# An adaptively modulated decoder layer with convolution, gated heads and feed-forward

A Trainium2 kernel in Tile, and a series of changes to it. Each change is traced through the code, then its result is given.

The kernel runs one decoder layer on 512 tokens of width 1024: a modulated norm, a gated convolution branch, four gated heads, an output mix and a feed-forward block. TensorE forms the fp32 weight products from three passes over `hi` and `lo` halves, while ScalarE, VectorE and GpSimd split operands, apply the convolutions and gather the norm sums. The feed-forward loop of 22 iterations keeps its split results in `af` and `asum`, and seven-product sums over `w_down`, staged through the DRAM tiles in `spill`, give the last projection. SBUF tiles rotate through tagged pools such as `slots`, `wpool`, `raws`, `cvs` and `adas`, and PSUM banks through the tags `mm`, `at` and `cv`. Tracked reads and writes order the engines, a buffer passes on when every access to its old tile is done, and `behind` and `in_order` add order on single engines.

## The inputs

The reference program's inputs, by name, type and shape:

~~~text
x: float32 [1, 512, 1024]
c: float32 [1, 1024]
ada_w: float32 [1, 1024, 6144]
ada_b: float32 [1, 6144]
mix_pre_g: float32 [1, 1024]
mix_post_g: float32 [1, 1024]
w_in: float32 [1, 1024, 6152]
qk_conv_w: float32 [1, 4, 2048]
qk_conv_b: float32 [1, 2048]
igate_b: float32 [1, 4]
fgate_b: float32 [1, 4]
ml_norm_g: float32 [1, 1024]
cv_dw_w: float32 [1, 31, 1024]
cv_dw_b: float32 [1, 1024]
cv_ln_g: float32 [1, 1024]
cv_ln_b: float32 [1, 1024]
w_out: float32 [1, 2048, 1024]
ffn_pre_g: float32 [1, 1024]
ffn_post_g: float32 [1, 1024]
ffn_up: float32 [1, 1024, 5632]
ffn_conv_w: float32 [1, 3, 5632]
ffn_conv_b: float32 [1, 5632]
ffn_down: float32 [1, 2816, 1024]
~~~

## The kernel

This version passes the check below. Parts that the changes do not touch are left out, as marked.

~~~python
from contextlib import ExitStack, contextmanager
import numpy as np
import concourse.bass as bass
import concourse.tile as tile
from concourse import mybir
from concourse._compat import with_exitstack
from concourse.masks import make_identity
F32 = mybir.dt.float32
F32R = mybir.dt.float32r
BF16 = mybir.dt.bfloat16
AF = mybir.ActivationFunctionType
ALU = mybir.AluOpType
PSUM = bass.MemoryType.PSUM
P = 128
D = 1024
T = 512
KT = D // P
NT = T // P
H = 4
DH = 256
DFF = 2816
NF = DFF // P
CK = 31
LATER = 100000
EPS = 1e-6
SLOTS = 44
ADAS = 2
SIDE = 5
WARM = (3, 8, 8, 2, 10)
CVS = 4
WSLOTS = 20
RAWS = 2
VEC = {}
# ... lines 34 to 41 left out
NVEC = _n
MIX = [*range(6), *range(8, 14), 6, 7, 14, 15]
@with_exitstack
def decoder_layer(ctx, tc, w_glu0, x, c, adaT, vecs, w_glu, w_qko, w_v0, w_v, w_out, w_up, w_down, out):
    nc = tc.nc
    V, S, G, PE = nc.vector, nc.scalar, nc.gpsimd, nc.tensor
    const = ctx.enter_context(tc.tile_pool(name="const", bufs=1))
    slots = ctx.enter_context(tc.tile_pool(name="slots", bufs=SLOTS))
    wpool = ctx.enter_context(tc.tile_pool(name="wpool", bufs=WSLOTS))
    raws = ctx.enter_context(tc.tile_pool(name="raws", bufs=RAWS))
    upool = ctx.enter_context(tc.tile_pool(name="upool", bufs=1))
    dram = ctx.enter_context(tc.tile_pool(name="dram", bufs=1, space=bass.MemoryType.DRAM))
    adas = ctx.enter_context(tc.tile_pool(name="adas", bufs=ADAS))
    small = ctx.enter_context(tc.tile_pool(name="small", bufs=6))
    psum = ctx.enter_context(tc.tile_pool(name="psum", bufs=1, space=PSUM))
    early_pool = tc.tile_pool(name="early", bufs=2)
    early_raws = early_pool.__enter__()
    @contextmanager
    def in_order():
        traced = nc.cur_bb.bb.instructions
        first = traced[-1]
        yield
        a = next(i for i in reversed(range(len(traced))) if traced[i] is first) + 1
        last = {}
        for ins in traced[a:]:
            if ins.engine in (V.engine, S.engine, G.engine):
                if ins.engine in last:
                    tc.add_manual_dep(ins, last[ins.engine].name, mybir.DependencyInfo(mybir.DependencyClass.NoSync, mybir.DependencyReason.DATA),
                                      reason="program order")
                last[ins.engine] = ins
    def slot(name, dt=F32):
        return slots.tile([P, T], dt, tag="t", name=name)
    def mmbank(name):
        return psum.tile([P, T], F32, tag="mm", bufs=4, name=name)
    def atbank(name):
        return psum.tile([P, T], F32, tag="at", bufs=2, name=name)
    cspool = tc.tile_pool(name="cspool", bufs=1, space=PSUM)
    cps = cspool.__enter__().tile([P, D], F32, name="cps")
    cvpool = []
    def cvbank(name):
        return cvpool[0].tile([P, T], F32, tag="cv", name=name)
    ident = const.tile([P, P], F32, name="ident")
    make_identity(nc, ident)
    ones = const.tile([P, P], F32, name="ones")
    V.memset(ones, 1.0)
    tri = const.tile([P, P], F32, name="tri")
    G.affine_select(out=tri, in_=ones, pattern=[[1, P]], compare_op=ALU.is_ge, fill=0.0, base=0, channel_multiplier=-1)
    cmask = const.tile([P, P], F32, name="cmask")
    V.memset(cmask, 0.0)
    G.affine_select(out=cmask, in_=cmask, pattern=[[1, P]], compare_op=ALU.is_ge, fill=1e30, base=0, channel_multiplier=-1)
    zero = const.tile([P, 1], F32, name="zero")
    V.memset(zero, 0.0)
    mhalf = const.tile([P, NT], F32, name="mhalf")
    V.memset(mhalf, -0.5)
    vec = const.tile([P, NVEC], F32, name="vec")
    cb = const.tile([P, D], F32, name="cb")
    crow = slots.tile([P, T], F32, tag="t", name="crow"), slots.tile([P, T], F32, tag="t", name="crow")
    for hf in range(2):
        nc.sync.dma_start(crow[hf][:1, :], c[hf * T : (hf + 1) * T].rearrange("(a n) -> a n", a=1))
    xn = [[slot(f"xn{tt}_{hf}") for hf in range(2)] for tt in range(NT)]
    def x_load(tts):
        for tt in tts:
            for hf in range(2):
                (nc.scalar if hf else nc.sync).dma_start(xn[tt][hf], x[tt * P : (tt + 1) * P, hf * T : (hf + 1) * T])
    x_load(range(2))
    FIRST = VEC["mix_pre_g"][1]
    def vcol(name, i):
        a = VEC[name][0] + i
        return vec[:, a : a + 1]
    def vcols(name, i, n):
        a = VEC[name][0] + i
        return vec[:, a : a + n]
    first_silu = const.tile([P, 1], F32, name="first_silu")
# ... lines 115 to 119 left out
    mod = const.tile([P, 48], F32, name="mod")
    spare = []
    cvw = const.tile([P, CK * KT], F32, name="cvw")
    ghalf = const.tile([P, KT], F32, name="ghalf")
    def ada_block(i, behind):
        if i % 6 < 4 and 24 <= i < 40:
            r = spare[0][:, 2 * (i % 6) : 2 * (i % 6) + 2, :].rearrange("p j t -> p (j t)")
        else:
            r = adas.tile([P, D], F32, tag="ada", name=f"ada_{i}")
        nc.scalar.dma_start(r, adaT[i // 2][:, (i % 2) * D : (i % 2 + 1) * D])
        junk = small.tile([P, D], BF16, tag="junk", bufs=1, name=f"junk_{i}")
        t = V.scalar_tensor_tensor(out=junk, in0=r, scalar=1.0, in1=cb, op0=ALU.mult, op1=ALU.mult, accum_out=mod[:, i : i + 1])
        tc.add_manual_dep(t.ins, behind.ins.name, mybir.DependencyInfo(mybir.DependencyClass.NoSync, mybir.DependencyReason.DATA),
                          reason="order on VectorE")
    def ada_done(a, b):
        V.tensor_tensor(out=mod[:, a:b], in0=mod[:, a:b], in1=vcols("ada_b", a, b - a), op=ALU.add)
    def w_split(src, name, pool=None, tag="w", eng=None):
        n = src.shape[1]
        pool = pool or wpool
        hi = pool.tile([P, T], F32R, tag=tag, name=f"{name}h")
        lo = pool.tile([P, T], F32R, tag=tag, name=f"{name}l")
        S.activation(hi[:, :n], src, AF.Copy)
        (eng or G).tensor_tensor(out=lo[:, :n], in0=src, in1=hi[:, :n].bitcast(F32), op=ALU.subtract)
        return hi, lo
    def w_load(view, name, pool=None, tag="w"):
        n = view.shape[1]
        r = raws.tile([P, 2048], F32, tag="raw", name=name)
        nc.sync.dma_start(r[:, :n], view)
        return [w_split(r[:, a : min(a + T, n)], f"{name}_{a}", pool, tag) for a in range(0, n, T)]
    def blk(pieces, b):
        hi, lo = pieces[b // 4]
        a = (b % 4) * P
        return hi[:, a : a + P], lo[:, a : a + P]
    def mm3(ps, a, b, start, stop, again=False):
        for i, (l, r) in enumerate(((a[0], b[0]), (a[0], b[1]), (a[1], b[0]))):
            PE.matmul(ps, l, r, start=start and i == 0, stop=stop and i == 2, skip_group_check=again)
    def colsum(acc, n, name):
        ps = atbank(name)
        for i in range(n // P):
            PE.matmul(ps[:, i : i + 1], acc[:, i * P : (i + 1) * P], ones[:, :1], start=True, stop=True)
        return ps
    def bcast(col, n, name, bank=atbank):
        ps = bank(name)
        for i in range(n // P):
            PE.matmul(ps[:, i * P : (i + 1) * P], col[:, i : i + 1].to_broadcast([P, P]), ident, start=True, stop=True)
        return ps
    def rms_bcast(ps, n, scale, name, bank=atbank):
        m = n // P
        t = small.tile([P, NT], F32, tag="rt", name=f"{name}_t")
        V.tensor_scalar(out=t[:, :m], in0=ps[:, :m], scalar1=scale, scalar2=EPS, op0=ALU.mult, op1=ALU.add)
        r = small.tile([P, NT], F32, tag="rr", name=f"{name}_r")
        G.tensor_tensor(out=r[:, :m], in0=t[:, :m], in1=mhalf[:, :m], op=ALU.pow)
        return bcast(r, n, f"{name}_b", bank)
    def rms_factor(acc, n, scale, name):
        return rms_bcast(colsum(acc, n, f"{name}_s"), n, scale, name)
    RD = float(D) ** 0.5
    first = []
    def first_load(k):
        r = (raws if k % 4 < 2 else early_raws).tile([P, 2048], F32, tag="raw", name=f"ada{k}")
        for i in range(2):
            nc.sync.dma_start(r[:, i * D : (i + 1) * D], adaT[k][:, i * D : (i + 1) * D])
        first.append(r)
    first_load(0)
    nc.sync.dma_start(vec[:, :FIRST], vecs[:, :FIRST])
    def turn_x(j, tt):
        PE.transpose(xT_ps[j][:, tt * P : (tt + 1) * P], xn[tt][j // NT][:, j % NT * P : (j % NT + 1) * P], ident)
    xT_ps = [mmbank(f"xT{j}") if j % 6 < 4 else atbank(f"xT{j}") for j in range(KT)]
    def x_scale(tt, xs):
        for hf in range(2):
            if hf or tt == NT - 1:
                S.activation(xn[tt][hf], xn[tt][hf], AF.Identity, scale=xs[:, 1:])
            else:
                V.tensor_scalar(out=xn[tt][hf], in0=xn[tt][hf], scalar1=xs[:, 1:], scalar2=None, op0=ALU.mult)
            for i in range(NT if hf == 0 else 2):
                turn_x(NT * hf + i, tt)
    def keep_busy(n, j=5):
        for _ in range(n):
            PE.transpose(xT_ps[j][:, 3 * P :], ident, ident)
# ... lines 198 to 202 left out
    for tt in range(NT):
        xsq = small.tile([P, 2], F32, tag="adap", name=f"xsq{tt}")
        V.scalar_tensor_tensor(out=xjunks[1], in0=xn[tt][1], scalar=1.0, in1=xn[tt][1], op0=ALU.mult, op1=ALU.mult, accum_out=xsq[:, 1:])
        S.activation(xjunks[0], xn[tt][0], AF.Square, accum_out=xsq[:, :1])
        xs = small.tile([P, 2], F32, tag="gsk", name=f"xs{tt}")
# ... lines 208 to 217 left out
    bp1 = const.tile([P, KT], F32, name="bp1")
    G.tensor_scalar(out=bp1, in0=vcols("ada_b", 0, 2 * KT).rearrange("p (j two) -> p j two", two=2)[:, :, 0], scalar1=1.0, scalar2=None,
                    op0=ALU.add)
    g32 = const.tile([P, KT], F32, name="g32")
# ... lines 222 to 228 left out
    def x_out(j, eng):
        if eng is S:
            S.activation(xr[j], xT_ps[j], AF.Copy)
        else:
            V.tensor_copy(xr[j], xT_ps[j])
    def u_tiles(name):
        hi = upool.tile([P, KT, T], F32R, tag="uh", name=f"{name}h")
        lo = upool.tile([P, KT, T], F32R, tag="ul", name=f"{name}l")
        return hi, lo, [(hi[:, j, :], lo[:, j, :]) for j in range(KT)]
    _, _, u = u_tiles("u")
    def make_u(j, src, n, gs, sh, rb, hi, lo, name):
        t = slots.tile([P, T], F32, tag="t", name=f"{name}t")[:, :n]
        V.scalar_tensor_tensor(out=t, in0=src, scalar=gs, in1=rb, op0=ALU.mult, op1=ALU.mult)
        S.activation(hi, t, AF.Identity, bias=sh)
        V.scalar_tensor_tensor(out=lo, in0=t, scalar=sh, in1=hi.bitcast(F32), op0=ALU.add, op1=ALU.subtract)
# ... lines 244 to 246 left out
    def glu_weights(i):
        glu_w[i] = w_load(w_glu[i], f"wglu{i}")
    banks0 = [mmbank(f"glu{i}") if i < 4 else atbank(f"glu{i}") for i in range(G0)]
    def part_sum(k, i):
        if i == 0:
            parts[k] = small.tile([P, 2], F32, tag="adap", name=f"adap{k}"), small.tile([P, 2], F32, tag="gsk", name=f"gsk{k}")
        part = parts[k][0]
        junk = small.tile([P, D], BF16, tag="junk", bufs=1, name=f"junk{k}_{i}")
        V.scalar_tensor_tensor(out=junk, in0=first[k][:, i * D : (i + 1) * D], scalar=1.0, in1=cps, op0=ALU.mult, op1=ALU.mult,
                               accum_out=part[:, i : i + 1])
    def part_gains(k):
        part, gsk = parts[k]
        V.tensor_scalar(out=gsk[:, :1], in0=part[:, :1], scalar1=bp1[:, k : k + 1], scalar2=g32[:, k : k + 1], op0=ALU.add, op1=ALU.mult)
        V.tensor_scalar(out=gsk[:, 1:], in0=part[:, 1:], scalar1=vcol("ada_b", 2 * k + 1), scalar2=None, op0=ALU.add)
    parts = {}
    rows0 = {}
    def w_rows(k):
        rows0[k] = adas.tile([P, D], F32, tag="ada", name=f"wglu0_{k}")
        nc.sync.dma_start(rows0[k][:, : G0 * P], w_glu0[k])
    def w_part(k, a, n):
        wk.append(w_split(rows0[k][:, a : a + n], f"wglu0_{k}_{a}"))
    def glu_pass(ps, i, p):
        a, b = ((0, 0), (1, 0), (0, 1))[p]
        PE.matmul(ps, blk(wk, i)[a], u[k][b], start=k == 0 and p == 0, stop=k == KT - 1 and p == 1)
    for k in range(KT):
# ... lines 272 to 279 left out
        if k == 2:
            nc.sync.dma_start(vec[:, FIRST:], vecs[:, FIRST:])
        hi, lo = u[k]
        if k == 0:
# ... lines 284 to 292 left out
            w_part(k, T, (G0 - 4) * P)
            V.tensor_scalar(out=xr[0], in0=xT_ps[0], scalar1=sc, scalar2=sh, op0=ALU.mult, op1=ALU.add)
            for j, eng in ((6, S), (4, V), (7, S), (5, S)):
                x_out(j, eng)
            G.tensor_tensor(out=lo, in0=xr[k], in1=hi.bitcast(F32), op=ALU.subtract)
            for i, p in ((0, 0), (1, 0), (0, 1), (2, 0), (1, 1), (3, 0), (2, 1), (4, 0), (3, 1), (5, 0), (4, 1), (5, 1)):
                glu_pass(banks0[i], i, p)
            for i, ps in enumerate(banks0):
                glu_pass(ps, i, 2)
        else:
            w_part(k, 0, T)
            w_part(k, T, (G0 - 4) * P)
# ... lines 305 to 307 left out
            sc, sh = parts[k][1][:, :1], parts[k][1][:, 1:]
            S.activation(hi, xr[k], AF.Identity, scale=sc, bias=sh)
            S.activation(xr[k], xr[k], AF.Identity, scale=sc, bias=sh)
            (V if k == KT - 1 else G).tensor_tensor(out=lo, in0=xr[k], in1=hi.bitcast(F32), op=ALU.subtract)
            if k < KT - 1:
                for p in range(3):
                    for i, ps in enumerate(banks0):
                        glu_pass(ps, i, p)
            else:
                for i, ps in enumerate(banks0):
                    glu_pass(ps, i, 0)
# ... lines 319 to 330 left out
    early_pool.__exit__(None, None, None)
    vpool = ctx.enter_context(tc.tile_pool(name="vpool", bufs=2))
    cvs = ctx.enter_context(tc.tile_pool(name="cvs", bufs=CVS))
    cvpool.append(ctx.enter_context(tc.tile_pool(name="cvpool", bufs=2, space=PSUM)))
    cvx = [None] * KT
    def glu_gate(i):
        t = slot(f"gt{i}")
        S.activation(t, glu_ps[i, 1], AF.Tanh, scale=0.5)
        V.scalar_tensor_tensor(out=t, in0=t, scalar=1.0, in1=glu_ps[i, 0], op0=ALU.add, op1=ALU.mult)
        cvx[i] = t
    def proj(ps, pieces, off):
        for k in range(KT):
            mm3(ps, blk(pieces, off + k), u[k], k == 0, k == KT - 1)
# ... lines 344 to 353 left out
    gz = const.tile([P, NT, 2 * H], F32, name="gz")
    GB = 2 * H
    def make_v(h):
        n = DH + (0 if h else GB)
        wv = []
        for q in range(0, KT, 4):
            r = raws.tile([P, 2048], F32, tag="raw", name=f"wv{h}_{q}")
            nc.sync.dma_start(r[:, : 4 * n], w_v[h - 1, q // 4] if h else w_v0[q // 4])
            if h:
                for i in range(2):
                    hi, lo = w_split(r[:, i * 2 * n : (i + 1) * 2 * n], f"wv{h}_{q + i}")
                    wv += [(hi[:, :n], lo[:, :n]), (hi[:, n:], lo[:, n:])]
            else:
                wv += [tuple(w[:, :n] for w in w_split(r[:, i * n : (i + 1) * n], f"wv{h}_{q + i}")) for i in range(4)]
        va = vpool.tile([P, 2 * T + 8], F32, tag="vh", name=f"v{h}").rearrange("p (c n) -> p c n", c=NT)
# ... lines 369 to 380 left out
    def conv4(ps, i, name):
        t = slot(f"{name}c")
        w = lambda tap: vcol("qk_conv_w", tap * 16 + i)
        S.activation(t, ps, AF.Identity, bias=vcol("qk_conv_b", i), scale=w(3))
        for d in range(1, 4):
            last_e[0] = V.scalar_tensor_tensor(out=t[:, d:], in0=ps[:, : T - d], scalar=w(3 - d), in1=t[:, d:], op0=ALU.mult, op1=ALU.add)
        S.activation(t, t, AF.Silu)
        return t
    hy = [None] * (2 * KT)
    heads = {}
    def head_load(h):
        pieces = []
        for part in range(3):
            pieces += w_load(w_qko[3 * h + part], f"wqko{h}_{part}")
        heads[h] = (pieces, [], [], [])
    def head_proj(h, i):
# ... lines 397 to 400 left out
        if i < 2:
            qs.append(conv4(ps, e, f"q{h}_{i}"))
        elif i < 4:
            ks.append(conv4(ps, 8 + e, f"k{h}_{i}"))
        else:
            t = slot(f"so{h}_{i}")
            S.activation(t, ps, AF.Tanh, scale=0.5)
            so.append(t)
    last_lo = [None]
    last_e = [None]
    def attention(h):
# ... lines 412 to 420 left out
        ssq = small.tile([P, NT], F32, tag="ssq", name=f"ssq{h}")
        dm = small.tile([P, NT], F32, tag="dm", name=f"dm{h}")
        hn = [slot(f"hn{h}_{i}") for i in range(2)]
        for tt in range(NT):
# ... lines 425 to 428 left out
            junk = small.tile([P, DH], BF16, tag="junk2", bufs=2, name=f"junko{h}_{tt}")
# ... lines 430 to 435 left out
        rd = small.tile([P, NT], F32, tag="rd", name=f"rd{h}")
        fac = small.tile([P, NT], F32, tag="fac", name=f"fac{h}")
# ... lines 438 to 461 left out
    def g16(name):
        return const.tile([P, NT, H], F32, name=name)
# ... lines 464 to 468 left out
    S.activation(fl, fu, AF.Ln)
    V.reciprocal(fr, fu)
    V.scalar_tensor_tensor(out=fa, in0=fu, scalar=-1.0, in1=fe, op0=ALU.add, op1=ALU.subtract)
    V.tensor_tensor(out=fr, in0=fr, in1=fa, op=ALU.mult)
    V.tensor_tensor(out=fl, in0=fl, in1=fr, op=ALU.subtract)
    V.scalar_tensor_tensor(out=lf, in0=fpre, scalar=0.0, in1=fl, op0=ALU.min, op1=ALU.subtract)
    OFF = [0, 512, 896, 1152]
    NS = [T - cc * P for cc in range(NT)]
    PLACE = [(0, 0), (1, 0), (2, 0), (1, 384)]
    def head_tiles(name, dt, three=None):
        three = three or [slots.tile([P, T], dt, tag="t", name=f"{name}{i}") for i in range(3)]
        return [three[s][:, a : a + n] for (s, a), n in zip(PLACE, NS)]
    E = [None] * H
    LO = 32
    Mhl = const.tile([P, T], F32R, name="Mhl")
    G.memset(Mhl.bitcast(F32), 0.0)
    pick = const.tile([P, H], F32R, name="pick")
# ... lines 486 to 488 left out
    def make_E(h):
        mb = atbank(f"Mb{h}")
        PE.matmul(mb, pick[:, h : h + 1].to_broadcast([P, P]), Mhl, start=True, stop=True)
        md = slot(f"Md{h}")
        V.tensor_tensor(out=md.rearrange("p (t m) -> p t m", t=NT), in0=mb.rearrange("p (t m) -> p t m", t=NT),
                        in1=cmask[:, None, :].to_broadcast([P, NT, P]), op=ALU.add)
        E[h] = head_tiles(f"E{h}", F32)
        for cc in range(NT):
            b = ga[:, cc, h : h + 1]
            S.activation(E[h][cc][:, :P], md[:, cc * P : (cc + 1) * P], AF.Exp, bias=b, scale=-1.0)
            if cc < NT - 1:
                S.activation(E[h][cc][:, P:], mb[:, (cc + 1) * P :], AF.Exp, bias=b, scale=-1.0)
# ... lines 501 to 505 left out
    for d in range(NT):
        PE.matmul(fv[:, d:, :], ones if d else tri, lf[:, : NT - d, :], start=d == 0, stop=d == NT - 1)
    Fc, ga = g16("Fc"), g16("ga")
    V.tensor_copy(Fc, fv)
# ... lines 510 to 513 left out
    for tt in range(NT):
        PE.transpose(aps[:H, tt * P : (tt + 1) * P], ga[:, tt, :], ident)
    Mr = slot("Mr")[:H, :]
    V.tensor_tensor_scan(out=Mr, data0=aps[:H, :], data1=zero[:H, :].to_broadcast([H, T]), initial=0.0, op0=ALU.max, op1=ALU.max)
    S.activation(Mhl[:H, :], Mr, AF.Copy)
# ... lines 519 to 529 left out
    RD = float(D) ** 0.5
    gains = const.tile([P, 4 * KT], F32, name="gains")
    rows_d = [dram.tile([D], F32, tag=f"row{i}", name=f"row_d{i}") for i in range(4)]
    def send_rows(a, n, queue=nc.scalar):
        ps = mmbank(f"gT{a}") if a == KT else atbank(f"gT{a}")
        PE.transpose(ps[:n, :P], gains[:, a : a + n], ident)
        t = slot(f"gTs{a}")[:, :P]
        V.tensor_copy(t[:n, :], ps[:n, :P])
        for i in range(n // KT):
            queue.dma_start(rows_d[a // KT + i].rearrange("(j p) -> j p", p=P), t[i * KT : (i + 1) * KT, :])
    def row(i, make, name, queue=nc.scalar):
        rows = make(name) if make is not cvtile else [make(f"{name}r{hf}") for hf in range(2)]
        for hf, r in enumerate(rows):
            queue.dma_start(r, rows_d[i][hf * T : (hf + 1) * T].partition_broadcast(P))
        return rows
    def gain(i, first, g):
        V.scalar_tensor_tensor(out=gains[:, i * KT : (i + 1) * KT], in0=mod[:, first : first + KT], scalar=RD, in1=vcols(g, 0, KT),
                               op0=ALU.mult, op1=ALU.mult)
    x1_d = [[dram.tile([P, T], F32, tag=f"x1d{tt}_{hf}", name=f"x1d{tt}_{hf}") for hf in range(2)] for tt in range(NT)]
    def cvtile(name):
        return cvs.tile([P, T], F32, tag="cvs", name=name)
    def sq_sum(src, col, name):
        junk = small.tile([P, T], BF16, tag="junk", bufs=1, name=f"{name}junk")
        S.activation(junk, src, AF.Square, accum_out=col)
    last_factor = [None]
    def token_factor(sq, name):
        t = small.tile([P, 1], F32, tag="tt", name=f"{name}t")
        last_factor[0] = V.tensor_scalar(out=t, in0=sq[:, :1], scalar1=sq[:, 1:2], scalar2=D * EPS, op0=ALU.add, op1=ALU.add)
        r = small.tile([P, 1], F32, tag="tr", name=f"{name}r")
        G.tensor_tensor(out=r, in0=t, in1=mhalf[:, :1], op=ALU.pow)
        return r
    def tok(tt):
        return slice(tt * P, (tt + 1) * P)
    KA = 8
    sc2 = mod[:, 24:40].rearrange("p (j two) -> p j two", two=2)
    msq = const.tile([P, 2 * NT], F32, name="msq")
    def wo_rows(hf, g):
        return w_load(w_out[hf, g], f"wo{hf}_{g}")
    mixa = [mmbank(f"mixa{tt}") for tt in range(NT)]
    def mix_first(n):
        if n % 4 == 0:
            wo[0] = wo_rows(0, n // 4)
        k = MIX[n]
        for tt, ps in enumerate(mixa):
            mm3(ps, (hy[k][0][:, tok(tt)], hy[k][1][:, tok(tt)]), wo[0][n % 4], n == 0, n == 2 * KT - 1)
    ys = [None] * KT
    ysum = const.tile([P, T], F32, name="ysum")
    ysq = const.tile([P, T], F32, name="ysq")
    def behind(ins, anchor):
        tc.add_manual_dep(ins.ins, anchor.ins.name, mybir.DependencyInfo(mybir.DependencyClass.NoSync, mybir.DependencyReason.DATA),
                          reason="order on an engine")
    def conv_tile(j, every=CK):
        cp = cvbank(f"cv{j}")
        w = lambda tap: cvw[:, tap * KT + j : tap * KT + j + 1]
        S.activation(cp, cvx[j], AF.Identity, bias=vcol("cv_dw_b", j), scale=w(CK - 1))
        side = None
        for d in range(1, SIDE + 1):
            t = cvs.tile([P, T], F32, tag="cvs", name=f"cs{j}_{d}")
            if d == 1:
                V.memset(t[:, :d], 0.0)
            S.activation(t[:, d:], cvx[j][:, : T - d], AF.Copy, scale=w(CK - 1 - d))
            if side is not None:
                G.tensor_tensor(out=side[:, d:], in0=side[:, d:], in1=t[:, d:], op=ALU.add)
            else:
                side = t
        for n, d in enumerate(range(SIDE + 1, CK)):
# ... lines 596 to 601 left out
        S.activation(y, cp, AF.Copy)
        if side is not None:
            G.tensor_tensor(out=y, in0=y, in1=side, op=ALU.add)
        ys[j] = y
# ... lines 606 to 614 left out
    FREE = 5
# ... lines 616 to 620 left out
    def taps():
        for j in range(FREE, KT):
            yield from conv_tile(j, 5)
            yield
    paced = taps()
    def pace():
        tc.cur_priority += LATER
        next(paced, None)
        tc.cur_priority -= LATER
    def norm_mean():
        tot = cvbank("ytot")
        PE.matmul(tot, ones, ysum, start=True, stop=True)
        dm = cvtile("ydm")
        V.scalar_tensor_tensor(out=dm, in0=tot, scalar=-1.0 / P, in1=ysum, op0=ALU.mult, op1=ALU.add)
        S.activation(dm, dm, AF.Square, scale=KT**-0.5)
        V.tensor_tensor(out=ysq, in0=ysq, in1=dm, op=ALU.add)
        for j in range(KT):
            V.scalar_tensor_tensor(out=ys[j], in0=tot, scalar=-1.0 / D, in1=ys[j], op0=ALU.mult, op1=ALU.add)
    yr = []
    def norm_sums():
        yr.append(colsum(ysq, T, "ry_s"))
    def norm_rows():
        yb = rms_bcast(yr[0], T, 1.0 / D, "ry", cvbank)
        for j in range(KT):
            V.tensor_tensor(out=ys[j], in0=ys[j], in1=yb, op=ALU.mult)
            S.activation(ys[j], ys[j], AF.Silu, bias=vcol("cv_ln_b", j), scale=vcol("cv_ln_g", j))
            hi, lo = slot(f"yh{j}", F32R), slot(f"yl{j}", F32R)
            S.activation(hi, ys[j], AF.Copy)
            V.tensor_tensor(out=lo, in0=ys[j], in1=hi.bitcast(F32), op=ALU.subtract)
            hy[KT + j] = (hi, lo)
    for h in range(H - 1):
# ... lines 652 to 684 left out
        if h < H - 2:
            turns = steps
        else:
            for _ in steps:
                pass
# ... lines 690 to 720 left out
    spare.append(upool.tile([P, KT, T], F32, tag="ul", name="spare"))
    for i in range(24, 40):
        ada_block(i, last_lo[0])
    ada_done(24, 40)
    for n in range(10, 2 * KT):
        mix_first(n)
        if n == 10:
            send_rows(0, KT)
    mg = [slot(f"mg{tt}") for tt in range(NT)]
    x1 = [[slot(f"x1_{tt}_{hf}") for hf in range(2)] for tt in range(NT)]
    wide1 = vpool.tile([P, 2 * T + 8], F32, tag="vh", name="g1r")
    g1r = row(0, lambda n: [wide1[:, :T], wide1[:, T : 2 * T]], "g1")
    for tt in range(NT):
        for hf in range(2):
            nc.scalar.dma_start(x1[tt][hf], x[tok(tt), hf * T : (hf + 1) * T])
    for tt, ps in enumerate(mixa):
        V.tensor_tensor(out=mg[tt], in0=ps, in1=g1r[0], op=ALU.mult)
        sq_sum(ps, msq[:, 2 * tt : 2 * tt + 1], f"mixa{tt}")
    banks = [atbank(f"mixb{tt}") if tt < 2 else cvbank(f"mixb{tt}") for tt in range(NT)]
    for n_, k in enumerate(MIX[:KA]):
        if n_ % 4 == 0:
# ... lines 742 to 748 left out
    HT = T // 2
    u2h = upool.tile([P, 2, KT, HT], F32R, tag="uh", name="u2h")
    u2l = upool.tile([P, 2, KT, HT], F32R, tag="ul", name="u2l")
    uns = {}
    def chain_sums(tt):
        ps = banks[tt]
        sq_sum(ps, msq[:, 2 * tt + 1 : 2 * tt + 2], f"mixb{tt}")
        un = adas.tile([P, D], F32, tag="ada", name=f"un{tt}")
        uns[tt] = [un[:, :T], un[:, T:]]
        V.tensor_tensor(out=uns[tt][1], in0=ps, in1=g1r[1], op=ALU.mult)
        return token_factor(msq[:, 2 * tt : 2 * tt + 2], f"rm{tt}")
    def chain_x(tt, r):
        xsq = small.tile([P, 2], F32, tag="xsq", name=f"xsq{tt}")
        for hf, m in enumerate((mg[tt], uns[tt][1])):
            V.scalar_tensor_tensor(out=x1[tt][hf], in0=m, scalar=r, in1=x1[tt][hf], op0=ALU.mult, op1=ALU.add)
            sq_sum(x1[tt][hf], xsq[:, hf : hf + 1], f"x1_{tt}_{hf}")
        for hf, un in enumerate(uns[tt]):
            V.tensor_tensor(out=un, in0=x1[tt][hf], in1=gs2r[hf], op=ALU.mult)
        return token_factor(xsq, f"rf{tt}")
    def chain_u(tt, r):
        for hf, un in enumerate(uns[tt]):
            V.scalar_tensor_tensor(out=un, in0=un, scalar=r, in1=sh2r[hf], op0=ALU.mult, op1=ALU.add)
    turned = {}
    def turn_tile(tt):
        turned[tt] = [atbank(f"xT{tt}_{hf}") for hf in range(2)]
        for tp, un in zip(turned[tt], uns[tt]):
            for i in range(NT):
                PE.transpose(tp[:, i * P : (i + 1) * P], un[:, i * P : (i + 1) * P], ident)
    def turn_out(tt):
        for hf, tp in enumerate(turned[tt]):
            js = slice(NT * hf, NT * (hf + 1))
            part = tp.rearrange("p (j t) -> p j t", j=NT)
            hi, lo = (z[:, tt // 2, js, (tt % 2) * P : (tt % 2 + 1) * P] for z in (u2h, u2l))
            S.activation(hi, part, AF.Copy)
            last_lo[0] = V.tensor_tensor(out=lo, in0=part, in1=hi.bitcast(F32), op=ALU.subtract)
    def mix_last(tt, a, b):
        for n_, k in enumerate(MIX[KA:]):
            if a <= n_ < b:
                mm3(banks[tt], (hy[k][0][:, tok(tt)], hy[k][1][:, tok(tt)]), wo[n_], False, n_ == 2 * KT - KA - 1)
    def raw_up(i):
        r = raws.tile([P, 2048], F32, tag="raw", name=f"wup{i}")
        nc.sync.dma_start(r, w_up[i])
        up_w[i] = []
        return r
    def up_split(i, r, pool, tag):
        q = len(up_w[i])
        up_w[i].append(w_split(r[:, q * T : (q + 1) * T], f"wup{i}_{q * T}", pool, tag, V))
    NE = 3
    early = []
    def up_half(th, i, only=None):
        for half, ps in enumerate(early[i]):
            if only not in (None, half):
                continue
            for k in range(KT):
                mm3(ps[:, th * HT : (th + 1) * HT], blk(up_w[i], half * KT + k), (u2h[:, th, k, :], u2l[:, th, k, :]), k == 0, k == KT - 1)
    up_w = {0: w_load(w_up[0], "wup0", slots, "t")}
    raw1 = raw_up(1)
    send_rows(KT, 2 * KT, nc.sync)
    gs2r = row(1, cvtile, "gs2", nc.sync)
    sh2r = row(2, cvtile, "sh2", nc.sync)
    raw2 = raw_up(2)
    early += [[mmbank(f"up{i}_{half}") for half in range(2)] for i in range(2)]
    with in_order():
# ... lines 812 to 840 left out
        up_split(2, raw2, wpool, "w")
        early.append([cvbank(f"up2_{half}") for half in range(2)])
        up_half(0, 2, 0)
        turn_tile(3)
# ... lines 845 to 850 left out
    for tt in range(NT):
        for hf in range(2):
            nc.scalar.dma_start(x1_d[tt][hf], x1[tt][hf])
    def halves(z):
        return z.rearrange("p (h t) -> p h t", h=2)
    def conv3(ps, i, name):
        t = cvtile(f"{name}c")
        w = lambda tap: vcol("ffn_conv_w", tap * 44 + i)
        S.activation(t, ps, AF.Identity, bias=vcol("ffn_conv_b", i), scale=w(2))
        for d in range(1, 3):
            V.scalar_tensor_tensor(out=t[:, d:], in0=ps[:, : T - d], scalar=w(2 - d), in1=t[:, d:], op0=ALU.mult, op1=ALU.add)
        return t
    JP = NF // 2
    GJ = 4
    AT = [3, 5, 6, 7, 9, 10, 11, 13, 14, 15, 17]
    spill = {q: dram.tile([P, JP * T], F32, tag=f"spill{q}", name=f"spill{q}") for q in ("t1", "t2", "t3", "t4", "s34", "a22")}
    sums = {}
    def weight_load(j):
        sums[j] = [slot(f"b{j}_{q}") for q in range(4)]
        for q, t in enumerate(sums[j]):
            behind(nc.scalar.dma_start(t, w_down[j][:, q * T : (q + 1) * T]), anchor[0])
    def weight_sums(j):
        b11, b12, b21, b22 = sums[j]
        V.tensor_tensor(out=b11, in0=b12, in1=b11, op=ALU.subtract)
        G.tensor_tensor(out=b12, in0=b22, in1=b12, op=ALU.subtract)
        V.tensor_tensor(out=b22, in0=b22, in1=b11, op=ALU.subtract)
        G.tensor_tensor(out=b21, in0=b21, in1=b22, op=ALU.subtract)
    def weight_store(j):
        for q, t in zip(("t1", "t3", "t4", "t2"), sums.pop(j)):
            behind(nc.scalar.dma_start(spill[q][:, j * T : (j + 1) * T], t), anchor[0])
    af, asum = [], []
    anchor = [None]
    def split_f(src, name, wide):
        if wide:
            hl = vpool.tile([P, 2 * T + 8], F32R, tag="vh", name=name)
            hi, lo = hl[:, :T], hl[:, T : 2 * T]
        else:
            hi, lo = slot(f"{name}h", F32R), slot(f"{name}l", F32R)
        S.activation(hi, src, AF.Copy)
        V.tensor_tensor(out=lo, in0=src, in1=hi.bitcast(F32), op=ALU.subtract)
        return hi, lo
    for i in range(NF):
        if i < NE:
            pa, pg = early[i]
        else:
            pieces = w_load(w_up[i], f"wup{i}")
            if i in AT:
                weight_load(AT.index(i))
            if i in (4, 8, 12, 16):
                ada_block(38 + i // 2, last_lo[0])
                ada_block(39 + i // 2, last_lo[0])
            if i == 19:
                ada_done(40, 48)
                gain(3, 40, "ffn_post_g")
            if i == 20:
                send_rows(3 * KT, KT)
                wide = adas.tile([P, D], F32, tag="ada", name="g2r")
                g2r = row(3, lambda n: [wide[:, :T], wide[:, T:]], "g2")
            both = []
            for half in range(2):
                ps = mmbank(f"up{i}_{half}")
                for k in range(KT):
                    mm3(halves(ps), blk(pieces, half * KT + k), (u2h[:, :, k, :], u2l[:, :, k, :]), k == 0, k == KT - 1)
                both.append(ps)
            pa, pg = both
        a = conv3(pa, i, f"fa{i}")
        g = conv3(pg, NF + i, f"fg{i}")
        anchor[0] = S.activation(g, g, AF.Silu)
        if i % 2 == 0:
            x_, r_ = slot(f"fx{i}"), slot(f"fr{i}")
        cs = slice(i % 2 * HT, (i % 2 + 1) * HT)
        V.tensor_tensor(out=x_[:, cs], in0=a[:, :HT], in1=g[:, :HT], op=ALU.mult)
        V.tensor_tensor(out=r_[:, cs], in0=a[:, HT:], in1=g[:, HT:], op=ALU.mult)
        if i % 2:
            y_, q_ = slot(f"fy{i}"), slot(f"fq{i}")
            G.tensor_tensor(out=y_[:, :HT], in0=r_[:, :HT], in1=r_[:, HT:], op=ALU.add)
            G.tensor_tensor(out=y_[:, HT:], in0=y_[:, :HT], in1=x_[:, :HT], op=ALU.subtract)
            G.tensor_tensor(out=q_[:, :HT], in0=x_[:, :HT], in1=r_[:, :HT], op=ALU.subtract)
            G.tensor_tensor(out=q_[:, HT:], in0=x_[:, HT:], in1=y_[:, HT:], op=ALU.subtract)
            af.append(split_f(x_, f"fx{i}", i == 1))
            asum.append(split_f(y_, f"fy{i}", i == 1))
            j = i // 2
            nc.scalar.dma_start(spill["s34"][:, j * T : (j + 1) * T], q_)
            nc.scalar.dma_start(spill["a22"][:, j * HT : (j + 1) * HT], r_[:, HT:])
        if i - 1 in AT:
            weight_store(AT.index(i - 1))
        if i in AT:
            weight_sums(AT.index(i))
    fsq = const.tile([P, 2 * NT], F32, name="fsq")
    banks = [[None, None] for _ in range(NT)]
    for tt, hf, make in [(2, 1, atbank), (3, 1, atbank), (0, 0, cvbank), (1, 0, cvbank), (0, 1, mmbank), (1, 1, mmbank), (2, 0, mmbank), (3, 0, mmbank)]:
        banks[tt][hf] = make(f"dn{tt}_{hf}")
    turn, at = [0], [0]
    ring = [upool.tile([P, KT, T], F32, tag=tag, name=f"ring{tag}").rearrange("p j t -> p (j t)") for tag in ("uh", "ul")]
    rings = [z[:, a : a + 2048] for a in (0, 2048) for z in ring]
    def product(weights, left, th, hf, name, js=range(JP), start=False, by_tile=JP):
        late = []
        for a in range(js.start, js.stop, GJ):
            m = min(GJ, js.stop - a)
            r = rings[at[0] % len(rings)] if at[0] > 1 else raws.tile([P, 2048], F32, tag="raw", name=f"{name}_{a}")
            at[0] += 1
            nc.sync.dma_start(r[:, : m * T].rearrange("p (j n) -> p j n", j=m), weights(a, a + m))
            for n in range(m):
                j = a + n
                turn[0] += 1
                w = w_split(r[:, n * T : (n + 1) * T], f"{name}_{j}", eng=V if turn[0] % 2 else G)
                if j < by_tile:
                    for q in range(2):
                        piece(left(j), q, w, banks[2 * th + q][hf], start and j == 0, j == js.stop - 1)
                else:
                    late.append((j, w))
        return late
    def piece(left, q, w, ps, start, stop):
        hi, lo, off = left
        ts = slice(off + q * P, off + (q + 1) * P)
        mm3(ps, (hi[:, ts], lo[:, ts]), w, start, stop, True)
    def plain(q):
        return lambda a, b: w_down[a:b, :, q * T : (q + 1) * T].rearrange("j p n -> p j n")
    def summed(q):
        return lambda a, b: spill[q][:, a * T : b * T].rearrange("p (j n) -> p j n", j=b - a)
    def keep(th, hf, name, make=cvtile):
        out = [make(f"{name}{q}") for q in range(2)]
        for q, t in enumerate(out):
            S.activation(t, banks[2 * th + q][hf], AF.Copy)
        return out
    def put(kept, th, hf):
        for q, t in enumerate(kept):
            ps = banks[2 * th + q][hf]
            V.tensor_tensor(out=ps, in0=ps, in1=t, op=ALU.add)
    def back(q, a, n, name):
        t = slot(f"{name}r")
        nc.scalar.dma_start(t[:, :n], spill[q][:, a : a + n])
        hi, lo = slot(f"{name}h", F32R), slot(f"{name}l", F32R)
        S.activation(hi[:, :n], t[:, :n], AF.Copy)
        G.tensor_tensor(out=lo[:, :n], in0=t[:, :n], in1=hi[:, :n].bitcast(F32), op=ALU.subtract)
        return hi, lo
    def back_a22(a):
        return back("a22", a * HT, min(T, (JP - a) * HT), f"a22_{a}")
    product(plain(0), lambda j: (*af[j], 0), 1, 1, "p1", start=True)
    p1 = keep(1, 1, "kp1")
    product(plain(2), lambda j: (*af[j], HT), 0, 0, "p2", start=True)
    put(p1, 0, 0)
    product(summed("t2"), lambda j: (*asum[j], HT), 1, 1, "p6")
    u2 = keep(1, 1, "ku2")
    s34 = [back("s34", j * T, T, f"s34_{j}") for j in range(JP)]
    product(summed("t1"), lambda j: (*asum[j], 0), 0, 1, "p5", start=True)
    p5 = keep(0, 1, "kp5")
    a22 = [back_a22(0)]
    product(summed("t3"), lambda j: (*s34[j], 0), 1, 1, "p7")
    u3 = keep(1, 1, "ku3", slot)
    put(p5, 1, 1)
    t4 = summed("t4")
    product(t4, lambda j: (*a22[0], 0), 1, 0, "p4a", range(1), start=True)
    put(u3, 1, 0)
    a22 += [back_a22(a) for a in range(2, JP, 2)]
    product(plain(3), lambda j: (*s34[j], HT), 0, 1, "p3")
    put(u2, 0, 1)
    res, xr = {}, {}
    def x1_load(tt):
        for hf in range(2):
            xr[tt, hf] = cvtile(f"xr{tt}_{hf}")
            nc.sync.dma_start(xr[tt, hf], x1_d[tt][hf])
    def square(tt, hf):
        sq_sum(banks[tt][hf], fsq[:, 2 * tt + hf : 2 * tt + hf + 1], f"dn{tt}_{hf}")
    def scaled(tt, hf):
        res[tt, hf] = slot(f"fo{tt}_{hf}")
        return V.tensor_tensor(out=res[tt, hf], in0=banks[tt][hf], in1=g2r[hf], op=ALU.mult)
    def finish(tt, r):
        for hf in (1, 0):
            z = res[tt, hf]
            V.scalar_tensor_tensor(out=z, in0=z, scalar=r, in1=xr[tt, hf], op0=ALU.mult, op1=ALU.add)
            nc.sync.dma_start(out[tok(tt), hf * T : (hf + 1) * T], z)
    def a22_left(j):
        return *a22[j // 2], j % 2 * HT
    late = product(t4, a22_left, 1, 0, "p4", range(1, JP), by_tile=JP - 4)
    for tt in range(2):
        x1_load(tt)
        for hf in range(2):
            square(tt, hf)
            scaled(tt, hf)
        finish(tt, token_factor(fsq[:, 2 * tt : 2 * tt + 2], f"ro{tt}"))
    for tt in range(2, NT):
        x1_load(tt)
        square(tt, 1)
        scaled(tt, 1)
    for tt in range(2, NT):
        for j, w in late:
            piece(a22_left(j), tt - 2, w, banks[tt][0], False, j == JP - 1)
        square(tt, 0)
        r = token_factor(fsq[:, 2 * tt : 2 * tt + 2], f"ro{tt}")
        behind(scaled(tt, 0), last_factor[0])
        finish(tt, r)
def _layout(i):
    f = lambda n: np.asarray(i[n])
    c_ = np.ascontiguousarray
    w_in = f("w_in")[0]
    def cols(w, n0):
        return w[:, n0 : n0 + P].reshape(-1, P, P).transpose(1, 0, 2)
    def tiles(w, starts, per):
        blocks = [cols(w, s).reshape(P, -1) for s in starts]
        return c_(np.stack([np.concatenate(blocks[a : a + per], 1) for a in range(0, len(blocks), per)]))
    vec = lambda v: v.reshape(-1, P).T
    taps = lambda w: np.concatenate([vec(r) for r in w], 1)
    gate_b = np.concatenate([f("igate_b")[0], f("fgate_b")[0]])
    ada_order = [b * KT + j for j in range(KT) for b in (1, 0)] + [2 * KT + j for j in range(KT)]
    ada_order += [b * KT + j for j in range(KT) for b in (4, 3)] + [5 * KT + j for j in range(KT)]
    adaT = f("ada_w")[0].T.reshape(48, P, D)[ada_order]
    vecs = {
        "ada_b": vec(f("ada_b")[0])[:, ada_order],
        "gate_b": np.broadcast_to(np.tile(gate_b, NT), (P, NT * 2 * H)),
        "qk_conv_w": taps(f("qk_conv_w")[0]), "cv_dw_w": taps(f("cv_dw_w")[0]), "ffn_conv_w": taps(f("ffn_conv_w")[0]),
    }
    vw = lambda w: c_(w.reshape(2, 4, P, -1).transpose(0, 2, 1, 3).reshape(2, P, -1))
    parts = [vecs[n] if n in vecs else vec(f(n)[0]) for n in VEC]
    qko = [(base + h * DH + e * P) for h in range(H) for base in (0, D, 3 * D) for e in range(2)]
    a0 = 4 * D + 2 * H
    wo = f("w_out")[0]
    return {
# ... lines 1069 to 1077 left out
        "w_out": c_(wo.reshape(2 * KT, P, 2, T)[MIX].reshape(4, NT, P, 2, T).transpose(3, 0, 2, 1, 4).reshape(2, 4, P, 4 * T)),
        "w_up": tiles(f("ffn_up")[0], [b * DFF + j * P for j in range(NF) for b in range(2)], 2),
        "w_down": c_(f("ffn_down")[0].reshape(NF // 2, 2, P, D).transpose(0, 2, 1, 3).reshape(NF // 2, P, 2 * D)),
    }
def kernel(**inputs):
# ... lines 1083 to 1086 left out
    for name, a in _layout(inputs).items():
        arrays[f"in_{name}"] = a
        args.append(nc.dram_tensor(f"in_{name}", a.shape, mybir.dt.from_np(a.dtype), kind="ExternalInput").ap())
    out = nc.dram_tensor("out", (T, D), F32, kind="ExternalOutput").ap()
# ... lines 1091 to 1097 left out
~~~

## The check

Each version is built for the chip and then run in the instruction-level simulator with its race detector on. The run must end, and the outputs must be finite and agree with the reference within bounds. A version can fail by a data race (a PSUM bank conflict among them), a semaphore race, a deadlock, NaN or inf, wrong values, a read of memory that it has not written, or a refusal by the build. The simulator fills memory that was never written with NaN and refuses most reads of bytes that still belong to an earlier tile. Tile gives a tile its slot at its first write; tiles of one tag take their slots in the order in which the code first writes them, while other ready work may be reordered; a deadlock over slots is found when the kernel is built.

## Change 1, to the kernel above

~~~diff
--- before.py
+++ after.py
@@ -23,7 +23,8 @@
 CK = 31
 LATER = 100000
 EPS = 1e-6
-SLOTS = 44
+SLOTS = 36
+SIDES = 8
 ADAS = 2
 SIDE = 5
 WARM = (3, 8, 8, 2, 10)
@@ -47,6 +48,7 @@
     V, S, G, PE = nc.vector, nc.scalar, nc.gpsimd, nc.tensor
     const = ctx.enter_context(tc.tile_pool(name="const", bufs=1))
     slots = ctx.enter_context(tc.tile_pool(name="slots", bufs=SLOTS))
+    sides = ctx.enter_context(tc.tile_pool(name="sides", bufs=SIDES))
     wpool = ctx.enter_context(tc.tile_pool(name="wpool", bufs=WSLOTS))
     raws = ctx.enter_context(tc.tile_pool(name="raws", bufs=RAWS))
     upool = ctx.enter_context(tc.tile_pool(name="upool", bufs=1))
@@ -71,6 +73,8 @@
                 last[ins.engine] = ins
     def slot(name, dt=F32):
         return slots.tile([P, T], dt, tag="t", name=name)
+    def side_tile(name):
+        return sides.tile([P, T], F32, tag="sd", name=name)
     def mmbank(name):
         return psum.tile([P, T], F32, tag="mm", bufs=4, name=name)
     def atbank(name):
@@ -334,7 +338,7 @@
     cvpool.append(ctx.enter_context(tc.tile_pool(name="cvpool", bufs=2, space=PSUM)))
     cvx = [None] * KT
     def glu_gate(i):
-        t = slot(f"gt{i}")
+        t = side_tile(f"gt{i}")
         S.activation(t, glu_ps[i, 1], AF.Tanh, scale=0.5)
         V.scalar_tensor_tensor(out=t, in0=t, scalar=1.0, in1=glu_ps[i, 0], op0=ALU.add, op1=ALU.mult)
         cvx[i] = t
@@ -533,7 +537,7 @@
     def send_rows(a, n, queue=nc.scalar):
         ps = mmbank(f"gT{a}") if a == KT else atbank(f"gT{a}")
         PE.transpose(ps[:n, :P], gains[:, a : a + n], ident)
-        t = slot(f"gTs{a}")[:, :P]
+        t = (side_tile if a == 3 * KT else slot)(f"gTs{a}")[:, :P]
         V.tensor_copy(t[:n, :], ps[:n, :P])
         for i in range(n // KT):
             queue.dma_start(rows_d[a // KT + i].rearrange("(j p) -> j p", p=P), t[i * KT : (i + 1) * KT, :])
@@ -727,7 +731,7 @@
         if n == 10:
             send_rows(0, KT)
     mg = [slot(f"mg{tt}") for tt in range(NT)]
-    x1 = [[slot(f"x1_{tt}_{hf}") for hf in range(2)] for tt in range(NT)]
+    x1 = [[side_tile(f"x1_{tt}_{hf}") for hf in range(2)] for tt in range(NT)]
     wide1 = vpool.tile([P, 2 * T + 8], F32, tag="vh", name="g1r")
     g1r = row(0, lambda n: [wide1[:, :T], wide1[:, T : 2 * T]], "g1")
     for tt in range(NT):
@@ -880,8 +884,10 @@
             behind(nc.scalar.dma_start(spill[q][:, j * T : (j + 1) * T], t), anchor[0])
     af, asum = [], []
     anchor = [None]
-    def split_f(src, name, wide):
-        if wide:
+    def split_f(src, name, wide, home=None):
+        if home is not None:
+            hi, lo = home
+        elif wide:
             hl = vpool.tile([P, 2 * T + 8], F32R, tag="vh", name=name)
             hi, lo = hl[:, :T], hl[:, T : 2 * T]
         else:
@@ -904,8 +910,6 @@
                 gain(3, 40, "ffn_post_g")
             if i == 20:
                 send_rows(3 * KT, KT)
-                wide = adas.tile([P, D], F32, tag="ada", name="g2r")
-                g2r = row(3, lambda n: [wide[:, :T], wide[:, T:]], "g2")
             both = []
             for half in range(2):
                 ps = mmbank(f"up{i}_{half}")
@@ -917,18 +921,23 @@
         g = conv3(pg, NF + i, f"fg{i}")
         anchor[0] = S.activation(g, g, AF.Silu)
         if i % 2 == 0:
-            x_, r_ = slot(f"fx{i}"), slot(f"fr{i}")
+            make = side_tile if i > AT[-1] + 1 else slot
+            x_, r_ = make(f"fx{i}"), make(f"fr{i}")
         cs = slice(i % 2 * HT, (i % 2 + 1) * HT)
         V.tensor_tensor(out=x_[:, cs], in0=a[:, :HT], in1=g[:, :HT], op=ALU.mult)
         V.tensor_tensor(out=r_[:, cs], in0=a[:, HT:], in1=g[:, HT:], op=ALU.mult)
         if i % 2:
-            y_, q_ = slot(f"fy{i}"), slot(f"fq{i}")
+            y_, q_ = make(f"fy{i}"), make(f"fq{i}")
             G.tensor_tensor(out=y_[:, :HT], in0=r_[:, :HT], in1=r_[:, HT:], op=ALU.add)
             G.tensor_tensor(out=y_[:, HT:], in0=y_[:, :HT], in1=x_[:, :HT], op=ALU.subtract)
             G.tensor_tensor(out=q_[:, :HT], in0=x_[:, :HT], in1=r_[:, :HT], op=ALU.subtract)
             G.tensor_tensor(out=q_[:, HT:], in0=x_[:, HT:], in1=y_[:, HT:], op=ALU.subtract)
-            af.append(split_f(x_, f"fx{i}", i == 1))
-            asum.append(split_f(y_, f"fy{i}", i == 1))
+            home = [None, None]
+            if i == NF - 1:
+                ends = [adas.tile([P, D], F32R, tag="ada", name=f"f{q}{i}") for q in "xy"]
+                home = [(z[:, :T], z[:, T:]) for z in ends]
+            af.append(split_f(x_, f"fx{i}", i == 1, home[0]))
+            asum.append(split_f(y_, f"fy{i}", i == 1, home[1]))
             j = i // 2
             nc.scalar.dma_start(spill["s34"][:, j * T : (j + 1) * T], q_)
             nc.scalar.dma_start(spill["a22"][:, j * HT : (j + 1) * HT], r_[:, HT:])
@@ -947,7 +956,8 @@
         late = []
         for a in range(js.start, js.stop, GJ):
             m = min(GJ, js.stop - a)
-            r = rings[at[0] % len(rings)] if at[0] > 1 else raws.tile([P, 2048], F32, tag="raw", name=f"{name}_{a}")
+            turn_at = at[0] % (RAWS + len(rings))
+            r = raws.tile([P, 2048], F32, tag="raw", name=f"{name}_{a}") if turn_at < RAWS else rings[turn_at - RAWS]
             at[0] += 1
             nc.sync.dma_start(r[:, : m * T].rearrange("p (j n) -> p j n", j=m), weights(a, a + m))
             for n in range(m):
@@ -978,7 +988,7 @@
             ps = banks[2 * th + q][hf]
             V.tensor_tensor(out=ps, in0=ps, in1=t, op=ALU.add)
     def back(q, a, n, name):
-        t = slot(f"{name}r")
+        t = side_tile(f"{name}r")
         nc.scalar.dma_start(t[:, :n], spill[q][:, a : a + n])
         hi, lo = slot(f"{name}h", F32R), slot(f"{name}l", F32R)
         S.activation(hi[:, :n], t[:, :n], AF.Copy)
@@ -1008,7 +1018,7 @@
     res, xr = {}, {}
     def x1_load(tt):
         for hf in range(2):
-            xr[tt, hf] = cvtile(f"xr{tt}_{hf}")
+            xr[tt, hf] = side_tile(f"xr{tt}_{hf}")
             nc.sync.dma_start(xr[tt, hf], x1_d[tt][hf])
     def square(tt, hf):
         sq_sum(banks[tt][hf], fsq[:, 2 * tt + hf : 2 * tt + hf + 1], f"dn{tt}_{hf}")
@@ -1022,15 +1032,18 @@
             nc.sync.dma_start(out[tok(tt), hf * T : (hf + 1) * T], z)
     def a22_left(j):
         return *a22[j // 2], j % 2 * HT
-    late = product(t4, a22_left, 1, 0, "p4", range(1, JP), by_tile=JP - 4)
+    g2r = row(3, lambda n: [slot(f"{n}r{hf}") for hf in range(2)], "g2", nc.sync)
     for tt in range(2):
         x1_load(tt)
+    late = product(t4, a22_left, 1, 0, "p4", range(1, JP), by_tile=JP - 4)
+    for tt in range(2, NT):
+        x1_load(tt)
+    for tt in range(2):
         for hf in range(2):
             square(tt, hf)
             scaled(tt, hf)
         finish(tt, token_factor(fsq[:, 2 * tt : 2 * tt + 2], f"ro{tt}"))
     for tt in range(2, NT):
-        x1_load(tt)
         square(tt, 1)
         scaled(tt, 1)
     for tt in range(2, NT):
~~~

The change moves eight buffers from the `slots` pool into a new `sides` pool, rehomes several tiles, puts the last `af`/`asum` pair in `adas`, and reorders the `g2r` and `xr` loads and the `product` buffers. Two things are to be checked: whether 36 `slots` buffers suffice for `af`, `asum` and `split_f`'s sources, and whether each `side_tile` user is released before the eight buffers come round.

Odd iterations 3 to 19 put four `split_f` tiles each in `slots`; iteration 1 uses `vpool`, iteration 21 the two `adas` buffers, last read by `ada_block` rows of iteration 16. In iteration 17, 28 such tiles, four sources and the `b10_` set fill 36. The spilled `r_` and `q_` and the split `x_` free three buffers; `weight_store`, behind iteration 18's Silu, frees the fourth. In iteration 19, 32 tiles and four sources fill 36, three come free likewise, and the `lo` of `y_` waits. `fx20` to `fq21` are side tiles, so `p1` and `p2` have every `af` pair. `p2` frees `af[1]`, and the `lo` exists before `p6` reads `asum[9]`.

In `sides`, `gt` ends with `norm_rows`, `x1` with its store to `x1_d`. `gTs24` and the four tiles of iterations 20 and 21 make five, ended by DMAs and splits. `back` sources end at their splits, whose targets, 22 `s34`, 12 `a22` and two `ku3`, total 36 once `p2` and `p5` finish; the two `g2r` tiles can follow `ku3`, which ends at `put(u3, 1, 0)`. Eight `xr` tiles fit eight buffers.

Verdict: it passes the check.

Result: the version passed the check.

## Change 2, on top of change 1

~~~diff
--- before.py
+++ after.py
@@ -537,7 +537,7 @@
     def send_rows(a, n, queue=nc.scalar):
         ps = mmbank(f"gT{a}") if a == KT else atbank(f"gT{a}")
         PE.transpose(ps[:n, :P], gains[:, a : a + n], ident)
-        t = (side_tile if a == 3 * KT else slot)(f"gTs{a}")[:, :P]
+        t = slot(f"gTs{a}")[:, :P]
         V.tensor_copy(t[:n, :], ps[:n, :P])
         for i in range(n // KT):
             queue.dma_start(rows_d[a // KT + i].rearrange("(j p) -> j p", p=P), t[i * KT : (i + 1) * KT, :])
@@ -866,11 +866,11 @@
         return t
     JP = NF // 2
     GJ = 4
-    AT = [3, 5, 6, 7, 9, 10, 11, 13, 14, 15, 17]
+    AT = [3, 4, 5, 7, 8, 9, 11, 12, 13, 15, 16]
     spill = {q: dram.tile([P, JP * T], F32, tag=f"spill{q}", name=f"spill{q}") for q in ("t1", "t2", "t3", "t4", "s34", "a22")}
     sums = {}
     def weight_load(j):
-        sums[j] = [slot(f"b{j}_{q}") for q in range(4)]
+        sums[j] = [side_tile(f"b{j}_{q}") for q in range(4)]
         for q, t in enumerate(sums[j]):
             behind(nc.scalar.dma_start(t, w_down[j][:, q * T : (q + 1) * T]), anchor[0])
     def weight_sums(j):
~~~

The change loads the `w_down` quarters into `side_tile` buffers on an earlier `AT` schedule and takes every `gTs` tile in `send_rows` from `slots`. Two things are to be checked: whether the eight `sides` buffers serve `x1`, overlapping `sums` sets and the later `x_`/`r_` tiles in turn, and whether `gTs24` can get a `slots` buffer while `af` and `asum` hold theirs.

The eight `x1` tiles leave `sides` when their DMAs to `x1_d` are done, and those need no side tile. Each `sums` set takes four buffers and `weight_store` ends it one iteration after its load, so two sets alternate through runs such as 3, 4, 5. The sets of iterations 15 and 16 are stored in 16 and 17, and the four tiles of 18 and 19, then of 20 and 21, follow them. This place holds.

In `slots`, odd iterations 3 to 19 hold 9 × 4 = 36 `af` and `asum` tiles, and `send_rows(3 * KT, KT)` asks for a thirty-seventh, `gTs24`. Until `V.tensor_copy` writes it, `gT24` keeps one of two `at` banks; `dn2_1` takes the other, so `dn3_1` waits. Each `p1` weight pair feeds both banks, so none is released: ten pairs fill the 20 `wpool` buffers, the eleventh waits, and the `p2` pairs come after it. `af` buffers are freed only by `p2`, `asum` buffers only after that. `gTs24` waits on `p2`, `p2` on `p1`, `p1` on `dn3_1`, and `dn3_1` on the copy into `gTs24`.

Verdict: it deadlocks.

Result: the version deadlocked.

~~~text
DeadlockException: Deadlock detected!
Tile gTs24_6329 (needed by I-6330, InstTensorCopy from kernel.py::541) is waiting for a slot of tag 't' of pool 'slots' (bufs=36); all of that tag's slots are held by fx11h_5505, fx11l_5506, fx13h_5717, fx13l_5718, fx15h_5913, fx15l_5914, fx17h_6117, fx17l_6118, fx19h_6299, fx19l_6300, fx3h_4689, fx3l_4690, fx5h_4901, fx5l_4902, fx7h_5097, fx7l_5098, fx9h_5309, fx9l_5310, fy11h_5509, fy11l_5510, fy13h_5721, fy13l_5722, fy15h_5917, fy15l_5918, fy17h_6121, fy17l_6122, fy19h_6303, fy19l_6304, fy3h_4693, fy3l_4694, fy5h_4905, fy5l_4906, fy7h_5101, fy7l_5102, fy9h_5313, fy9l_5314.
Tile dn3_1_6490 (needed by I-6508, InstMatmult from kernel.py::159) is waiting for a slot of tag 'at' of pool 'psum' (bufs=2); all of that tag's slots are held by dn2_1_6489, gT24_6327.
[cut]
~~~

## Change 3, on top of change 1

~~~diff
--- before.py
+++ after.py
@@ -866,11 +866,11 @@
         return t
     JP = NF // 2
     GJ = 4
-    AT = [3, 5, 6, 7, 9, 10, 11, 13, 14, 15, 17]
+    AT = [3, 4, 5, 7, 8, 9, 11, 12, 13, 15, 16]
     spill = {q: dram.tile([P, JP * T], F32, tag=f"spill{q}", name=f"spill{q}") for q in ("t1", "t2", "t3", "t4", "s34", "a22")}
     sums = {}
     def weight_load(j):
-        sums[j] = [slot(f"b{j}_{q}") for q in range(4)]
+        sums[j] = [side_tile(f"b{j}_{q}") for q in range(4)]
         for q, t in enumerate(sums[j]):
             behind(nc.scalar.dma_start(t, w_down[j][:, q * T : (q + 1) * T]), anchor[0])
     def weight_sums(j):
~~~

The change takes the four `sums` tiles of `weight_load` from `side_tile` instead of `slot` and shifts most `AT` entries earlier. Two things are to be checked: whether `weight_store` frees each `sums` set in time for the next loads within eight `sides` buffers, and whether `x1`, `gTs24` and the `x_`, `r_`, `y_`, `q_` tiles from iteration 18 on fit the same rotation.

A set takes four of the eight buffers, so two sets fit. `AT` runs 3, 4, 5, then 7, 8, 9, then 11, 12, 13, then 15, 16. The third load of a run, in iteration 5 for instance, needs the buffers of iteration 3, whose `weight_store` is written at the end of iteration 4. That store waits on `weight_sums` on VectorE and GpSimd and on the Silu in `anchor[0]`; none of these takes a side tile. Each set is therefore gone before the load that needs its buffers.

The eight `x1` tiles come before the first set and end with the DMAs to `x1_d`. `AT[-1] + 1` is 17, so iterations 18 to 21 use `side_tile`. The sets of 15 and 16 are stored in 16 and 17, which leaves eight buffers for nine tiles: four of 18 and 19, `gTs24`, four of 20 and 21. The ninth can follow `fx18`, whose split targets exist, because `slots` holds 32 tiles and the four of iteration 19 make 36. `gTs24` ends with its DMA to `rows_d[3]`, and its copy frees the `at` bank for `dn3_1`.

Verdict: it passes the check.

Result: the version passed the check.

## Change 4, to the kernel above

~~~diff
--- before.py
+++ after.py
@@ -1022,15 +1022,18 @@
             nc.sync.dma_start(out[tok(tt), hf * T : (hf + 1) * T], z)
     def a22_left(j):
         return *a22[j // 2], j % 2 * HT
-    late = product(t4, a22_left, 1, 0, "p4", range(1, JP), by_tile=JP - 4)
+    g2r = row(3, lambda n: [slot(f"{n}r{hf}") for hf in range(2)], "g2", nc.sync)
     for tt in range(2):
         x1_load(tt)
+    late = product(t4, a22_left, 1, 0, "p4", range(1, JP), by_tile=JP - 4)
+    for tt in range(2, NT):
+        x1_load(tt)
+    for tt in range(2):
         for hf in range(2):
             square(tt, hf)
             scaled(tt, hf)
         finish(tt, token_factor(fsq[:, 2 * tt : 2 * tt + 2], f"ro{tt}"))
     for tt in range(2, NT):
-        x1_load(tt)
         square(tt, 1)
         scaled(tt, 1)
     for tt in range(2, NT):
~~~

The change loads `g2r` again into two `slot` tiles before the last `product`, and moves all the `x1_load` calls ahead of the first `finish`. Two things are to be checked: whether the eight `xr` tiles can pass through the four `cvs` buffers with each released before its successor's load, and whether the new `g2r` tiles find `slots` buffers and receive the complete `rows_d[3]`.

`cvs` has four buffers. `kp1`, `kp5` and `ku2` used them before, and `put(p1, 0, 0)`, `put(p5, 1, 1)` and `put(u2, 0, 1)`, their readers, are all written before the first `x1_load`. The loads for tt 0 and 1 take the four buffers, and those for tt 2 and 3 wait. What releases the first four is the `V.scalar_tensor_tensor` in `finish(0)` and `finish(1)`, which reads `xr[tt, hf]`. It needs `res`, the token factor and those first loads, but no later load and no `out` DMA, so the waiting loads on `nc.sync` always get their buffers.

`p2` and `p5`, written before this `g2r`, release `af` and `asum`. 22 `s34`, 12 `a22` and two `ku3` tiles make 36, each `back` source ends at its split, and two more stay under 44. `send_rows(3 * KT, KT)` writes all 8 × 128 elements of `rows_d[3]` in one DMA, and the tracked read in `row` waits for it; the Trainium skill's page "DMA: Bandwidth & Descriptors" states that the full 16 means the data has landed. `scaled` looks `g2r` up when called, so it multiplies by the new tiles.

Verdict: it passes the check.

Result: the version passed the check.

## Change 5, on top of change 3

~~~diff
--- before.py
+++ after.py
@@ -934,8 +934,9 @@
             G.tensor_tensor(out=q_[:, HT:], in0=x_[:, HT:], in1=y_[:, HT:], op=ALU.subtract)
             home = [None, None]
             if i == NF - 1:
-                ends = [adas.tile([P, D], F32R, tag="ada", name=f"f{q}{i}") for q in "xy"]
-                home = [(z[:, :T], z[:, T:]) for z in ends]
+                ring = [upool.tile([P, KT, T], F32, tag=tag, name=f"ring{tag}").rearrange("p j t -> p (j t)") for tag in ("uh", "ul")]
+                ends = [ring[1][:, 2048 + n * T : 2048 + (n + 1) * T].bitcast(F32R) for n in range(4)]
+                home = [ends[:2], ends[2:]]
             af.append(split_f(x_, f"fx{i}", i == 1, home[0]))
             asum.append(split_f(y_, f"fy{i}", i == 1, home[1]))
             j = i // 2
~~~

The change places the last iteration's `af` and `asum` halves in the upper part of an early `ringul` tile in `upool` instead of two `adas` tiles. Two things are to be checked: whether all reads of `u2l` finish before `split_f` writes `ends`, and whether the later `ringul` tile can take the single `ul` buffer when `product` first loads weights into it.

`u2l` is last read by the `mm3` calls of iteration 21. Their banks feed `conv3`, whose results make `x_`, and `split_f` reads `x_` to write `ends`. The `ul` tag has one buffer, which the early `ringul` tile gets at that write, once every read of `u2l` is done. This place holds.

After the loop, `ring` is built again, so `rings` refers to a second `ringul` tile. `p1` makes three loads: two in `raws` and one in `rings[0]`, which lies in `uh`. The first load of `p2` has `turn_at` 3 and goes to `rings[1]`, the first write of the second `ringul`. The one `ul` buffer still belongs to the early tile, which holds `af[10]` and `asum[10]`. Its release needs the j = 10 pieces of `p2`, and also those of `p6` and `p5`.

`p2` cannot split its first weights before that load, and the `w` tiles of `p6` and `p5` are first written after those of `p2`. The load waits for the early tile, the early tile for `p2`, `p6` and `p5`, and all three for the load.

Verdict: it deadlocks.

Result: the version deadlocked.

~~~text
DeadlockException: Deadlock detected!
Tile ringul_6498 (needed by I-6618, InstDMACopy from kernel.py::963) is waiting for a slot of tag 'ul' of pool 'upool' (bufs=1); all of that tag's slots are held by ringul_6481.
Tile s34_0h_6854 (needed by I-6856, InstActivation from kernel.py::995) is waiting for a slot of tag 't' of pool 'slots' (bufs=36); all of that tag's slots are held by fx11h_5505, fx11l_5506, fx13h_5717, fx13l_5718, fx15h_5913, fx15l_5914, fx17h_6117, fx17l_6118, fx19h_6299, fx19l_6300, fx3h_4689, fx3l_4690, fx5h_4901, fx5l_4902, fx7h_5097, fx7l_5098, fx9h_5309, fx9l_5310, fy11h_5509, fy11l_5510, fy13h_5721, fy13l_5722, fy15h_5917, fy15l_5918, fy17h_6121, fy17l_6122, fy19h_6303, fy19l_6304, fy3h_4693, fy3l_4694, fy5h_4905, fy5l_4906, fy7h_5101, fy7l_5102, fy9h_5313, fy9l_5314.
[cut]
~~~

## Change 6, on top of change 3

~~~diff
--- before.py
+++ after.py
@@ -921,13 +921,12 @@
         g = conv3(pg, NF + i, f"fg{i}")
         anchor[0] = S.activation(g, g, AF.Silu)
         if i % 2 == 0:
-            make = side_tile if i > AT[-1] + 1 else slot
-            x_, r_ = make(f"fx{i}"), make(f"fr{i}")
+            x_, r_ = slot(f"fx{i}"), slot(f"fr{i}")
         cs = slice(i % 2 * HT, (i % 2 + 1) * HT)
         V.tensor_tensor(out=x_[:, cs], in0=a[:, :HT], in1=g[:, :HT], op=ALU.mult)
         V.tensor_tensor(out=r_[:, cs], in0=a[:, HT:], in1=g[:, HT:], op=ALU.mult)
         if i % 2:
-            y_, q_ = make(f"fy{i}"), make(f"fq{i}")
+            y_, q_ = slot(f"fy{i}"), slot(f"fq{i}")
             G.tensor_tensor(out=y_[:, :HT], in0=r_[:, :HT], in1=r_[:, HT:], op=ALU.add)
             G.tensor_tensor(out=y_[:, HT:], in0=y_[:, :HT], in1=x_[:, :HT], op=ALU.subtract)
             G.tensor_tensor(out=q_[:, :HT], in0=x_[:, :HT], in1=r_[:, :HT], op=ALU.subtract)
~~~

The change takes `x_`, `r_`, `y_` and `q_` from `slot` in every iteration, where the last iterations took them from `side_tile`. Two things are to be checked: whether 36 `slots` buffers can supply those tiles in iterations 18 to 21 beside the live `af` and `asum`, and whether any `af` buffers these iterations need are freed by `product` work not waiting on them.

Odd iterations 3 to 17 leave 8 × 4 = 32 `af` and `asum` tiles in `slots`. `fx18`, `fr18`, `fy19` and `fq19` make 36. The DMAs to `spill["a22"]` and `spill["s34"]` free `fr18` and `fq19` for the two halves of `x_`, and `fx18`, once split, goes to the `hi` of `y_`. The `lo` of `y_` then faces 32 + 3 tiles and `fy19`. That instruction itself reads `fy19`, so the thirty-sixth buffer cannot come free first.

An `af` buffer is released after `p1` and `p2` have both read it, an `asum` buffer after `p6` and `p5`. The last piece of `p1` reads `af[10]`, split from `fx20`. `fx20` is now a `slots` tile first written after the `lo` of `fy19`, so it waits behind it. `product` writes every `p1` piece before any `p2` piece, and the Trainium skill's page "TensorE: Matmul & The Clock Gate" states that MATMULs start and complete in program order. The `lo` waits on `p2`, `p2` on the j = 10 pieces of `p1`, those on `fx20`, and `fx20` on the `lo`.

Verdict: it deadlocks.

Result: the version deadlocked.

~~~text
DeadlockException: Deadlock detected!
Tile s34_8r_6900 (needed by I-6901, InstDMACopy from kernel.py::991) is waiting for a slot of tag 'sd' of pool 'sides' (bufs=8); all of that tag's slots are held by s34_0r_6852, s34_1r_6858, s34_2r_6864, s34_3r_6870, s34_4r_6876, s34_5r_6882, s34_6r_6888, s34_7r_6894.
[cut]
~~~
